# Transformer block with two attention kinds and product-key expert feed-forward

A Trainium2 kernel in raw Bass, and a series of changes to it. Each change is traced through the code, then its result is given.

Weight chunks stream through four `raw` slots on the sync queue; ScalarE makes a `hi` part, VectorE the `lo` remainder, and TensorE sums the products of the split parts in PSUM. One `body` function on each of these three engines walks the same chunks and phases (`qk`, `v`, `gate`, `oa`, `ob`, `out`, `pq`, `u`; `down` has loops of its own), with ScalarE staging two chunks ahead and VectorE one. Parts of attention, gating, expert ranking and normalisation run as `after` callbacks inside those loops. SBUF buffers are placed by hand in one slab and reused between phases. Ordering across engines is by explicit semaphores such as `lo_ready`, `chunk_used`, `block_summed` and `merged_lo`, some of which start above zero so that the first waits pass.

## The inputs

The reference program's inputs, by name, type and shape:

~~~text
x: float32 [1, 256, 2048]
rel_bias: float32 [32, 20]
norm_mix_g: float32 [1, 2048]
w_in: float32 [1, 2048, 10240]
sink_a: float32 [1, 8]
w_oa: float32 [1, 1024, 2048]
w_ob: float32 [1, 512, 2048]
w_out: float32 [1, 2048, 2048]
norm_ffn_g: float32 [1, 2048]
peer_wq: float32 [1, 2048, 2048]
peer_keys: float32 [1, 8, 2, 128, 128]
peer_u: float32 [1, 16384, 2048]
peer_v: float32 [1, 16384, 2048]
norm_final_g: float32 [2048]
~~~

## The kernel

This version passes the check below. Parts that the changes do not touch are left out, as marked.

~~~python
from contextlib import ExitStack
import numpy as np
import concourse.bass as bass
from concourse import mybir
F32 = mybir.dt.float32
F32R = mybir.dt.float32r
BF16 = mybir.dt.bfloat16
U32 = mybir.dt.uint32
ALU = mybir.AluOpType
ACT = mybir.ActivationFunctionType
AX = mybir.AxisListType
P = 128
T = 256
TT = T // P
D = 2048
KT = D // P
HD = 128
A_Q, A_KV = 8, 2
A_GROUP = A_Q // A_KV
B_G, B_S = 3, 4
B_H = B_G * B_S
HEADS = A_Q + B_H
B_PATTERNS = ((128, 1), (512, 4), (2048, 16))
N_BUCKETS, MAX_DISTANCE = 32, 1024
SCALE = HD ** -0.5
PH, NK, TOPK = 8, 128, 16
HC = 2 * PH
EPS = 1e-6
NEG = -1e30
LOWEST = -3.0e38
CW = 1024
RAW, LOS = 4, 2
BODY = 4
N_QK, N_V, N_GATE = A_Q + B_H + A_KV + B_H, A_KV + B_H, 2 * KT
CHUNKS = {"qk": 2 * N_QK, "v": 2 * N_V, "gate": 2 * N_GATE, "oa": KT, "ob": KT // 2,
          "out": 2 * KT, "pq": 2 * HC, "u": 2 * NK, "down": 2 * NK}
BLOCKS = {"qk": N_QK, "v": N_V, "gate": N_GATE, "oa": KT, "ob": KT, "out": KT, "pq": HC, "u": NK}
# ... lines 38 to 43 left out
N_CHUNKS = _c
N_BIAS = 384
N_DELTA = 512
N_ROWS = N_BUCKETS + 1 + B_G
# ... lines 48 to 63 left out
def head_kinds():
    kinds = np.zeros((1 + B_G, HEADS), np.float32)
    kinds[0, :A_Q] = 1.0
    for g in range(B_G):
        kinds[1 + g, A_Q + g * B_S:A_Q + (g + 1) * B_S] = 1.0
    return kinds
class Steps:
    def __init__(self, eng, sem):
        self.eng, self.sem, self.base, self.n, self.it, self.per = eng, sem, 0, 0, None, 0
    def loop(self, it, per):
        self.it, self.per, self.n = it, per, 0
    def end_loop(self, count):
        assert self.n == self.per, (self.n, self.per)
        self.base += self.per * count
        self.it, self.n = None, 0
    def did(self, ins):
        ins.then_inc(self.sem, 1)
        self.n += 1
        return ins
    def wait(self):
        at = self.base + self.n
        self.eng.wait_ge(self.sem, at if self.it is None else self.it * self.per + at)
    def flat(self):
        self.base += self.n
        self.n = 0
def build(nc, A, out):
    with ExitStack() as ctx:
        def sem(name):
            return ctx.enter_context(nc.semaphore(name))
        total = nc.sbuf_bytes_remaining // 32 * 32 - 32
        ctx.enter_context(nc.sbuf_tensor("slab", [P, total], mybir.dt.uint8))
        base = nc.sbuf_base - total
        KB = 1024
        RING, MOVE = base, base + 40 * KB
        ARENA = MOVE + 32 * KB
        MISC = ARENA + 128 * KB
        end = base + total
        def at(name, off, shape, dt=F32):
            return nc.alloc_sbuf_tensor_at(name, shape, dt, offset=off)
# ... lines 103 to 107 left out
        def small(name, shape, dt=F32):
            n = int(np.prod(shape[1:])) * 4
            t = at(name, misc[0], shape, dt)
            misc[0] += -(-n // 32) * 32
            assert misc[0] <= end, name
            return t
# ... lines 114 to 180 left out
        x2 = at("x2", MOVE + 14 * KB, [P, TT, D])
        zero = at("zero", MOVE + 30 * KB, [P, 512], BF16)
        g_final = at("g_final", ARENA, [P, D])
        squares = at("squares", ARENA + 8 * KB, [P, D])
        y = at("y", ARENA + 16 * KB, [P, TT, D])
        ps = [ctx.enter_context(nc.psum_tensor(f"ps{i}", [P, 512], F32)) for i in range(8)]
        line_dram = nc.dram_tensor("line_scratch", [HEADS * N_DELTA], F32)
        x1_dram = nc.dram_tensor("x1_scratch", [P, TT * D], F32)
        small_in, x_in, keys_in, x_again_in, bias_in = sem("small_in"), sem("x_in"), sem("keys_in"), sem("x_again_in"), sem("bias_in")
        raw_landed = [sem(f"raw_landed{i}") for i in range(RAW)]
        hi_ready = sem("hi_ready")
        lo_ready = sem("lo_ready")
        chunk_used = sem("chunk_used")
        upper_ready = sem("upper_ready")
        block_summed = sem("block_summed")
        dve_step, act_step = sem("dve_step"), sem("act_step")
        consts = sem("consts")
        settled = sem("settled")
        line_sum, line_ready, line_out = sem("line_sum"), sem("line_ready"), sem("line_out")
        bias_flipped, bias_ready = sem("bias_flipped"), sem("bias_ready")
        sq_ready, ssq_ready, ssq_sum = sem("sq_ready"), sem("ssq_ready"), sem("ssq_sum")
        inv_ready, root_ready = sem("inv_ready"), sem("root_ready")
        norm_ready, norm_hi, move_ready = sem("norm_ready"), sem("norm_hi"), sem("move_ready")
        vt_turned, vn_ready = sem("vt_turned"), sem("vn_ready")
        q_staged, v_staged = sem("q_staged"), sem("v_staged")
        scores_done, max_ready, exp_done, prob_ready = (
            sem("scores_done"), sem("max_ready"), sem("exp_done"), sem("prob_ready"))
        prob_turned, prob_copied, pv_done, o_ready = (
            sem("prob_turned"), sem("prob_copied"), sem("pv_done"), sem("o_ready"))
        att_hi, att_ready = sem("att_hi"), sem("att_ready")
        sig_ready, merged_ready, merged_hi, merged_lo = (
            sem("sig_ready"), sem("merged_ready"), sem("merged_hi"), sem("merged_lo"))
        x1_ready, x1_sq, sq_added = sem("x1_ready"), sem("x1_sq"), sem("sq_added")
        x1_turned, x1_copied, x1_out = sem("x1_turned"), sem("x1_copied"), sem("x1_out")
# ... lines 215 to 226 left out
        def flat(ap):
            return ap.rearrange("p a t -> p (a t)")
        def pick1(t, i):
            return flat(t[:, bass.ds(i, 1), :])
        @block.sync
        def _(sp):
            def load(name, it, s, first=False):
                c = CHUNK0[name] + BODY * it + s
                if not first:
                    sp.wait_ge(lo_ready, c - RAW + 1)
                src = A["w_" + name][bass.ds(BODY * it + s, 1), :, :].rearrange("a p n -> p (a n)")
                sp.dma_start(raw[s][:], src).then_inc(raw_landed[s], 16)
            sp.dma_start(x_t[:], A["x_t"]).then_inc(x_in, 16)
            for s in range(BODY):
                load("qk", 0, s, first=True)
            sp.dma_start(g_mix[:], A["g_mix"]).then_inc(small_in, 16)
            sp.dma_start(g_ffn[:], A["g_ffn"]).then_inc(small_in, 16)
            sp.dma_start(ident[:], A["ident"]).then_inc(small_in, 16)
            sp.dma_start(flip[:], A["flip"]).then_inc(small_in, 16)
            sp.dma_start(rows_sb[:], A["bias_rows"]).then_inc(small_in, 16)
            sp.dma_start(table_sb[0:N_BUCKETS, :], A["rel_bias"]).then_inc(small_in, 16)
            sp.dma_start(table_sb[N_BUCKETS:N_ROWS, :], A["head_kinds"]).then_inc(small_in, 16)
            sp.dma_start(sinks[:], spread(A["sink_a"], A_Q)).then_inc(small_in, 16)
            sp.wait_ge(line_ready, 1)
            sp.dma_start(line_dram.ap().rearrange("(h m) -> h m", h=HEADS), line_sb[:]).then_inc(line_out, 16)
            sp.wait_ge(line_out, 16)
            sp.dma_start(hankel[:], slant(line_dram)).then_inc(bias_in, 16)
            with sp.Fori(1, CHUNKS["qk"] // BODY) as it:
                for s in range(BODY):
                    load("qk", it, s)
            for name in ("v", "gate", "oa", "ob"):
                with sp.Fori(0, CHUNKS[name] // BODY) as it:
                    for s in range(BODY):
                        load(name, it, s)
                if name == "oa":
                    sp.wait_ge(att_ready, 1)
                    sp.dma_start(x_again[:], A["x_t"]).then_inc(x_again_in, 16)
            with sp.Fori(0, CHUNKS["out"] // BODY) as it:
                for s in range(BODY):
                    load("out", it, s)
            for s in range(BODY):
                load("pq", 0, s)
            sp.wait_ge(merged_lo, KT + 2)
            sp.dma_start(keys_sb[:], A["keys"]).then_inc(keys_in, 16)
            sp.wait_ge(x1_copied, 8)
            sp.dma_start(x1_dram.ap(), x1_nat[:].rearrange("p a d -> p (a d)")).then_inc(x1_out, 16)
            with sp.Fori(1, CHUNKS["pq"] // BODY) as it:
                for s in range(BODY):
                    load("pq", it, s)
            with sp.Fori(0, CHUNKS["u"] // BODY) as it:
                for s in range(BODY):
                    load("u", it, s)
            for s in range(BODY):
                load("down", 0, s)
            sp.wait_ge(x1_out, 16)
            sp.wait_ge(move_free, 1)
            sp.dma_start(x2[:].rearrange("p a d -> p (a d)"), x1_dram.ap()).then_inc(x2_in, 16)
            with sp.Fori(1, CHUNKS["down"] // BODY // 2) as it:
                for s in range(BODY):
                    load("down", it, s)
            sp.wait_ge(act_lo_ready, 40)
            sp.dma_start(g_final[:], spread(A["g_final"], D)).then_inc(g_final_in, 16)
            with sp.Fori(CHUNKS["down"] // BODY // 2, CHUNKS["down"] // BODY) as it:
                for s in range(BODY):
                    load("down", it, s)
            for tt in range(TT):
                sp.wait_ge(y_ready, tt + 1)
# ... lines 294 to 296 left out
        def _(pool):
# ... lines 298 to 313 left out
            nc.gpsimd.iota(iota16[:], [[1, TOPK]], base=0, channel_multiplier=0,
                           allow_small_or_imprecise_dtypes=True).then_inc(iota_ready, 1)
            pool.wait_ge(move_free, 1)
            nc.gpsimd.iota(iota128[:], [[1, P]], base=0, channel_multiplier=0,
                           allow_small_or_imprecise_dtypes=True).then_inc(iota_ready, 1)
            nc.gpsimd.memset(zero[:], 0.0).then_inc(zero_ready, 1)
        @block.scalar
        def _(a):
            def hi_of(cb, it, s):
                slot = s % RAW
                a.wait_ge(raw_landed[slot], it * 16 + (cb // 4 + s // 4) * 16 + 16)
                a.wait_ge(chunk_used, it * BODY + cb + s + 1)
                nc.scalar.copy(hi[slot][:], raw[slot][:]).then_inc(hi_ready, 1)
            def upper_of(b, bank, used):
                a.wait_ge(chunk_used, used + RAW)
                a.wait_ge(block_summed, b + 1)
                nc.scalar.copy(upper[bank][:], ps[bank][:, T:2 * T]).then_inc(upper_ready, 1)
            def body(name, it, after=None):
                c0, b0 = CHUNK0[name], BLOCK0[name]
                for s in range(BODY):
                    hi_of(c0, it, s + 2)
                    if name == "oa":
                        upper_of(it * 4 + b0 + s, s % 2, it * BODY + c0 + s + 1)
                    elif name == "ob":
                        for e in range(2):
                            upper_of(it * 8 + b0 + 2 * s + e, e, it * BODY + c0 + s + 1)
                            if after:
                                after(it, 2 * s + e)
                        continue
                    elif s % 2:
                        upper_of(it * 2 + b0 + s // 2, s // 2, it * BODY + c0 + s + 1)
                    if after:
                        after(it, s)
# ... lines 347 to 353 left out
            a.wait_ge(line_sum, 1)
            nc.scalar.copy(line_sb[:], ps[6][0:HEADS, :]).then_inc(line_ready, 1)
            a.wait_ge(inv_ready, 1)
            nc.scalar.activation(rstd[:], work[:], ACT.Sqrt).then_inc(root_ready, 1)
# ... lines 358 to 360 left out
            for h in range(HEADS):
                a.wait_ge(bias_flipped, h + 1)
                nc.scalar.copy(bias[:, h, :], ps[6 + h % 2][:, 0:N_BIAS]).then_inc(bias_ready, 1)
            with a.Fori(0, CHUNKS["qk"] // BODY) as it:
                body("qk", it)
# ... lines 366 to 374 left out
            def heads_a(h, s):
                if s == 0:
                    a.wait_ge(max_ready, h + 1)
                    for u in range(2):
                        nc.scalar.activation(prob[:, u, 0, :], prob[:, u, 0, :], ACT.Exp, bias=stat[:, u:u + 1],
                                             accum_out=stat[:, 2 + u:3 + u]).then_inc(exp_done, 1)
                    nc.scalar.activation(stat[:, 4:6], stat[:, 0:2], ACT.Exp, bias=sinks[:, bass.ds(h, 1)]
                                         ).then_inc(exp_done, 1)
                if s == 2:
                    a.wait_ge(prob_turned, h + 2)
                    nc.scalar.copy(prob_t[:, 0, :, :], ps[3][:].rearrange("p (k q) -> p k q", k=TT)).then_inc(prob_copied, 1)
                if s == 3:
                    a.wait_ge(pv_done, h + 1)
                    nc.scalar.copy(pick1(qk, h), ps[5][:, 0:T]).then_inc(o_ready, 1)
# ... lines 389 to 411 left out
            def gate_a(it, s):
                n = it * 4 + s
                a.wait_ge(merged_ready, n + 1)
                nc.scalar.activation(sig[s % 2][:], pick1(gates, n), ACT.Sigmoid).then_inc(sig_ready, 1)
            with a.Fori(0, CHUNKS["oa"] // BODY) as it:
                body("oa", it, gate_a)
            def gate_b(it, s):
                n = it * 8 + s
                a.wait_ge(merged_ready, n + KT + 1)
                nc.scalar.activation(sig[s % 2][:], pick1(gates, n + KT), ACT.Sigmoid).then_inc(sig_ready, 1)
                a.wait_ge(merged_ready, n + KT + 3)
                nc.scalar.copy(move[:, bass.ds(n, 1), 0:T].rearrange("p a t -> p (a t)"), merged[s % 2][:]
                               ).then_inc(merged_hi, 1)
            with a.Fori(0, CHUNKS["ob"] // BODY) as it:
                body("ob", it, gate_b)
            def square(it, s):
                if s % 2:
                    n = it * 2 + s // 2
                    a.wait_ge(x1_ready, n + 1)
                    a.wait_ge(sq_added, n + 1)
                    nc.scalar.activation(sq1[s // 2][:], pick1(x1, n), ACT.Square).then_inc(x1_sq, 1)
# ... lines 433 to 439 left out
            for q in range(4):
                a.wait_ge(norm_ready, KT + 4 * q + 4)
                nc.scalar.copy(move[:, 4 * q:4 * q + 4, 0:T], h2[:, 4 * q:4 * q + 4, :]).then_inc(norm_hi, 1)
            def keep_scores(it, s):
# ... lines 444 to 458 left out
            def gelu(it, s):
                if s % 2:
                    j = it * 2 + s // 2
                    a.wait_ge(block_summed, j + BLOCK0["u"] + 3)
                    nc.scalar.activation(pick1(act, j), upper[s // 2][:], ACT.Gelu).then_inc(act_ready, 1)
# ... lines 464 to 469 left out
            UR = TT * PH
# ... lines 471 to 478 left out
            def act_hi_of(j, r):
                a.wait_ge(chunk_used, j * 2 + CHUNK0["down"] - 2 + RAW)
                nc.scalar.copy(act_hi[r][:], pick1(act, j)).then_inc(act_hi_ready, 1)
            a.wait_ge(gated, T // 4 + 2)
            act_hi_of(0, 0)
            def down(it, last=False):
                c0 = CHUNK0["down"]
                for s in range(BODY):
                    if not (last and s >= 2):
                        hi_of(c0, it, s + 2)
                    if s % 2 == 0 and not (last and s == 2):
                        act_hi_of(it * 2 + s // 2 + 1, (s // 2 + 1) % 2)
            with a.Fori(0, CHUNKS["down"] // BODY - 1) as it:
                down(it)
            down(CHUNKS["down"] // BODY - 1, last=True)
            a.wait_ge(down_done, 1)
            for tt in range(TT):
# ... lines 496 to 502 left out
        def _(v):
            me = Steps(v, dve_step)
            did, wait = me.did, me.wait
            def lo_of(cb, it, s):
                v.wait_ge(hi_ready, it * BODY + cb + s + 1)
                v.wait_ge(chunk_used, it * BODY + cb + s - LOS + 1 + RAW)
                nc.vector.tensor_tensor(lo[s % LOS][:], raw[s % RAW][:], hi[s % RAW][:].bitcast(F32), ALU.subtract
                                        ).then_inc(lo_ready, 1)
            def sum_of(b, bank, dst):
                v.wait_ge(upper_ready, b + 1)
                nc.vector.tensor_tensor(dst, ps[bank][:, 0:T], upper[bank][:], ALU.add).then_inc(block_summed, 1)
# ... lines 514 to 522 left out
                wait()
            def normed(src, dst, g, n0):
                for k in range(KT):
                    nc.vector.scalar_tensor_tensor(out=dst[:, k, :], in0=src[:, k, :], scalar=g[:, k:k + 1],
                                                   in1=rstd[:], op0=ALU.mult, op1=ALU.mult).then_inc(norm_ready, 1)
                for q in range(4):
                    v.wait_ge(norm_hi, 4 * n0 + q + 1)
                    nc.vector.tensor_tensor(move[:, 4 * q:4 * q + 4, T:2 * T], dst[:, 4 * q:4 * q + 4, :],
                                            move[:, 4 * q:4 * q + 4, 0:T].bitcast(F32), ALU.subtract).then_inc(move_ready, 1)
            def settle():
                v.sem_inc(settled, 1)
            def body(name, it, after=None):
                for s in range(BODY):
                    lo_of(CHUNK0[name], it, s + 1)
                    if after:
                        after(it, s)
            v.sem_inc(block_summed, 2)
            v.sem_inc(top_ready, 2)
            v.sem_inc(merged_ready, 2)
            v.sem_inc(merged_lo, 2)
            v.sem_inc(sq_added, 2)
            v.sem_inc(gated, 2)
            nc.vector.memset(ones[:], 1.0).then_inc(consts, 1)
            v.wait_ge(sq_ready, 1)
            nc.vector.tensor_reduce(ssq[:], x_sq[:].rearrange("p k t -> p t k"), AX.X, ALU.add).then_inc(ssq_ready, 1)
            v.wait_ge(ssq_sum, 1)
            did(nc.vector.tensor_scalar(mean[:], ps[5][:, 0:T], 1.0 / D, EPS, ALU.mult, ALU.add))
            wait()
            rsqrt_of(mean[:], work[:], rstd[:], 1)
            v.wait_ge(small_in, 16 * 8)
            normed(x_t, x_sq, g_mix, 0)
            did(nc.vector.tensor_scalar(neg_sinks[:], sinks[:], -1.0, None, ALU.mult))
            lo_of(0, 0, 0)
            me.flat()
            def keep_qk(it, s):
                if s % 2:
                    n = it * 2 + s // 2
                    sum_of(n + BLOCK0["qk"], s // 2, pick1(qk, n))
            with v.Fori(0, CHUNKS["qk"] // BODY) as it:
                body("qk", it, keep_qk)
            def keep_vt(it, s):
                if s % 2:
                    n = it * 2 + s // 2
                    v.wait_ge(vt_turned, n + 1)
                    sum_of(n + BLOCK0["v"], s // 2, v_t[s // 2][:])
            with v.Fori(0, CHUNKS["v"] // BODY) as it:
                body("v", it, keep_vt)
            def biased(h, g, u, bank, off):
                did(nc.vector.scalar_tensor_tensor(
                    out=prob[:, u, g, :], in0=ps[bank][:, u * T:(u + 1) * T], scalar=SCALE,
                    in1=flat(bias[:, bass.ds(h, 1), off:off + T]), op0=ALU.mult, op1=ALU.add))
            def keep_gate(it, s):
                if s % 2:
                    n = it * 2 + s // 2
                    sum_of(n + BLOCK0["gate"], s // 2, pick1(gates, n))
            def divided(n, w):
                did(nc.vector.reciprocal(stat[:, 6:8], stat[:, 2:4]))
                wait()
                for u in range(2):
                    nc.vector.tensor_scalar(prob[:, u, 0:w, :], prob[:, u, 0:w, :], stat[:, 6 + u:7 + u], None, ALU.mult
                                            ).then_inc(prob_ready, 1)
            v.wait_ge(bias_ready, HEADS)
            with v.Fori(0, A_Q) as h:
                me.loop(h, 5)
                def heads_a(it, s):
                    if s == 0:
                        v.wait_ge(scores_done, h + 2)
                        v.wait_ge(prob_turned, h + 1)
                        for u in range(2):
                            biased(h, 0, u, 2, P - u * P)
                        wait()
                        did(nc.vector.tensor_reduce(stat[:, 0:2], prob[:, :, 0, :], AX.X, ALU.max, negate=True))
                        wait()
                        nc.vector.tensor_scalar(stat[:, 0:2], stat[:, 0:2], neg_sinks[:, bass.ds(h, 1)], None, ALU.min
                                                ).then_inc(max_ready, 1)
                    if s == 1:
                        v.wait_ge(exp_done, h * 3 + 3)
                        did(nc.vector.tensor_tensor(stat[:, 2:4], stat[:, 2:4], stat[:, 4:6], ALU.add))
                        wait()
                        divided(h, 1)
                    keep_gate(it, s)
                body("gate", h, heads_a)
            me.end_loop(A_Q)
            with v.Fori(0, B_S) as s4:
                me.loop(s4, 7)
                def heads_b(half):
                    def f(it, s):
# ... lines 610 to 615 left out
                        if half == 0 and s == 2:
                            wait()
                            nc.vector.tensor_reduce(stat[:, 0:2], prob[:], AX.XY, ALU.max, negate=True).then_inc(max_ready, 1)
                        if half == 1 and s == 0:
                            v.wait_ge(exp_done, s4 * 2 + 3 * A_Q + 2)
# ... lines 621 to 634 left out
                    v.wait_ge(block_summed, n + BLOCK0["oa"] + 3)
                    v.wait_ge(sig_ready, n + 1)
                    nc.vector.tensor_tensor(pick1(gates, n), merged[e][:], sig[e][:], ALU.mult).then_inc(merged_ready, 1)
                body("oa", it, gate_a)
            with v.Fori(0, CHUNKS["ob"] // BODY) as it:
                me.loop(it, 2 * BODY)
                def gate_b(it, s):
                    for e in range(2):
                        n = it * 8 + (2 * s + e)
                        v.wait_ge(merged_lo, n + 1)
                        sum_of(n + BLOCK0["ob"], e, merged[e][:])
                        v.wait_ge(block_summed, n + BLOCK0["ob"] + 3)
                        v.wait_ge(sig_ready, n + KT + 1)
                        did(nc.vector.tensor_tensor(merged[e][:], merged[e][:], sig[e][:], ALU.mult))
                        wait()
                        nc.vector.tensor_tensor(merged[e][:], merged[e][:], pick1(gates, n), ALU.add).then_inc(merged_ready, 1)
                    for e in range(2):
                        n = it * 8 + (2 * s + e)
                        v.wait_ge(merged_hi, n + 1)
                        nc.vector.tensor_tensor(move[:, bass.ds(n, 1), T:2 * T].rearrange("p a t -> p (a t)"), merged[e][:],
                                                move[:, bass.ds(n, 1), 0:T].rearrange("p a t -> p (a t)").bitcast(F32),
                                                ALU.subtract).then_inc(merged_lo, 1)
                body("ob", it, gate_b)
            me.end_loop(CHUNKS["ob"] // BODY)
# ... lines 659 to 678 left out
            with v.Fori(0, CHUNKS["pq"] // BODY) as it:
                me.loop(it, 16)
                def rank(it, s):
                    if s % 2:
                        n = it * 2 + s // 2
                        v.wait_ge(key_scores, n + 1)
                        sum_of(n + BLOCK0["pq"], s // 2, query[s // 2][:])
                    if s == 3:
                        for e in range(2):
                            n = it * 2 + e
                            v.wait_ge(score_ready, n + 3)
                            v.wait_ge(top_kept, n + 1)
                            top, idx, sc = top_now[e], idx_now[e], score[e]
                            settle()
                            for tt in range(TT):
                                did(nc.vector.max(top[:, tt, 0:8], sc[:, tt, :]))
                            wait()
                            settle()
                            for tt in range(TT):
                                did(nc.vector.match_replace(score_b[:, tt, :], top[:, tt, 0:8], sc[:, tt, :], LOWEST))
                            for tt in range(TT):
                                did(nc.vector.max_index(idx[:, tt, 0:8], top[:, tt, 0:8], sc[:, tt, :]))
                            wait()
                            settle()
                            for tt in range(TT):
                                did(nc.vector.max(top[:, tt, 8:16], score_b[:, tt, :]))
                            wait()
                            settle()
                            nc.vector.max_index(idx[:, 0, 8:16], top[:, 0, 8:16], score_b[:, 0, :])
                            nc.vector.max_index(idx[:, 1, 8:16], top[:, 1, 8:16], score_b[:, 1, :]).then_inc(top_ready, 1)
                body("pq", it, rank)
            me.end_loop(CHUNKS["pq"] // BODY)
            def keep_u(it, s):
                if s % 2:
                    j = it * 2 + s // 2
                    sum_of(j + BLOCK0["u"], s // 2, upper[s // 2][:])
            v.wait_ge(iota_ready, 1)
            v.wait_ge(top_kept, HC + 2)
            with v.Fori(0, TT * PH) as it:
                me.loop(it, 16)
                halves = top_s[:].rearrange("p t h c k -> p (t h) c k")
                rows = top_i[:].rearrange("p t h c k -> p (t h) c k")
                def best(it, s):
                    if s == 0:
                        a = halves[:, bass.ds(it, 1), 0, :].rearrange("p a k -> p (a k)").unsqueeze(2).to_broadcast([P, TOPK, TOPK])
                        b = halves[:, bass.ds(it, 1), 1, :].rearrange("p a k -> p (a k)").unsqueeze(1).to_broadcast([P, TOPK, TOPK])
                        did(nc.vector.tensor_tensor(cand[:].rearrange("p (a b) -> p a b", a=TOPK), a, b, ALU.add))
                        wait()
                        settle()
                        did(nc.vector.max(best_s[:, 0:8], cand[:]))
                        wait()
                        settle()
                        did(nc.vector.match_replace(cand_b[:], best_s[:, 0:8], cand[:], LOWEST))
                    if s == 1:
                        did(nc.vector.max_index(best_j[:, 0:8], best_s[:, 0:8], cand[:]))
                        did(nc.vector.tensor_scalar(soft_s[:, 0:1], best_s[:, 0:1], -1.0, None, ALU.mult))
                        wait()
                        settle()
                        nc.vector.max(best_s[:, 8:16], cand_b[:]).then_inc(best_ready, 1)
                        v.wait_ge(best_ready, it + 1)
                    if s == 2:
                        did(nc.vector.max_index(best_j[:, 8:16], best_s[:, 8:16], cand_b[:]))
                        wait()
                        did(nc.vector.tensor_scalar(half_u[:, 0, :], best_j[:], 4, None, ALU.logical_shift_right))
                        did(nc.vector.tensor_scalar(half_u[:, 1, :], best_j[:], 15, None, ALU.bitwise_and))
                        wait()
                        did(nc.vector.tensor_copy(half_f[:], half_u[:]))
# ... lines 746 to 764 left out
                def pick_found(t, it):
                    return t[:].rearrange("p t (h k) -> p (t h) k", k=TOPK)[:, bass.ds(it, 1), :].rearrange("p a k -> p (a k)")
                def one(c):
                    return nc.vector.tensor_tensor(pick[:], half_f[:, c, :].unsqueeze(2).to_broadcast([P, TOPK, TOPK]),
                                                   iota16[:].unsqueeze(1).to_broadcast([P, TOPK, TOPK]), ALU.is_equal)
                def own(it, c):
                    r = rows[:, bass.ds(it, 1), c, :].rearrange("p a k -> p (a k)").unsqueeze(1).to_broadcast([P, TOPK, TOPK])
                    return nc.vector.tensor_tensor(pick_b[:], pick[:], r, ALU.mult)
                def put(it, c, dst):
                    return nc.vector.tensor_reduce(pick_found(dst, it), pick_b[:], AX.X, ALU.add)
# ... lines 775 to 781 left out
            def gated_of(it, r):
                v.wait_ge(gates_spread, 2 * it + (r + 3))
                a4 = act[:, :, bass.ds(8 * it + 4 * r, 4)].rearrange("p j u -> p u j")
                nc.vector.tensor_tensor(a4, a4, ps[r][:].rearrange("p (u j) -> p u j", u=4), ALU.mult).then_inc(gated, 1)
# ... lines 786 to 801 left out
            def act_lo_of(j, r):
                v.wait_ge(act_hi_ready, j + 1)
                nc.vector.tensor_tensor(act_lo[r][:], pick1(act, j), act_hi[r][:].bitcast(F32), ALU.subtract
                                        ).then_inc(act_lo_ready, 1)
            v.wait_ge(gated, T // 4 + 2)
            act_lo_of(0, 0)
            def down(it, last=False):
                for s in range(BODY):
                    if not (last and s == 3):
                        lo_of(CHUNK0["down"], it, s + 1)
                    if s % 2 == 0 and not (last and s == 2):
                        act_lo_of(it * 2 + (s // 2 + 1), (s // 2 + 1) % 2)
# ... lines 814 to 827 left out
            for tt in range(TT):
                nc.vector.scalar_tensor_tensor(out=y[:, tt, :], in0=x2[:, tt, :], scalar=stat[:, 4 + tt:5 + tt],
                                               in1=g_final[:], op0=ALU.mult, op1=ALU.mult).then_inc(y_ready, 1)
        @block.tensor
        def _(pe):
            def products(slot, lslot, items):
                for n, (bank, col, m, first, last) in enumerate(items):
                    def high():
                        return nc.tensor.matmul(ps[bank][:], hi[slot][:, col:col + P], m, start=first, stop=last)
                    def low():
                        return nc.tensor.matmul(ps[bank][:, 0:T], lo[lslot][:, col:col + P], m[:, 0:T], start=False,
                                                stop=False, skip_group_check=True)
                    if last:
                        low()
                        ins = high()
                    else:
                        high()
                        ins = low()
                ins.then_inc(chunk_used, 1)
            def body(name, it, src=move, after=None):
                c0, b0 = CHUNK0[name], BLOCK0[name]
                for s in range(BODY):
                    if name == "oa":
                        b = it * 4 + (b0 + s)
                        items = [(s % 2, k * P, src[:, k, :], k == 0, k == 7) for k in range(8)]
                    elif name == "ob":
                        b = it * 8 + (b0 + 2 * s)
                        items = [(e, (4 * e + k) * P, src[:, A_Q + k, :], k == 0, k == 3) for e in range(2) for k in range(4)]
                    else:
                        b = it * 2 + (b0 + s // 2)
                        half = s % 2
                        items = [(s // 2, k * P, src[:, 8 * half + k, :], half == 0 and k == 0, half == 1 and k == 7)
                                 for k in range(8)]
                    pe.wait_ge(lo_ready, it * BODY + (c0 + s + 1))
                    if name in ("oa", "ob") or s % 2 == 0:
                        pe.wait_ge(block_summed, b + (2 if name == "ob" else 1))
                    products(s % RAW, s % LOS, items)
                    if after:
                        after(it, s)
            pe.sem_inc(chunk_used, RAW)
            pe.sem_inc(vt_turned, 2)
            pe.sem_inc(scores_done, 1)
            pe.sem_inc(prob_turned, 1)
            pe.sem_inc(key_scores, 2)
            pe.sem_inc(gates_spread, 2)
            pe.wait_ge(consts, 1)
            pe.wait_ge(ssq_ready, 1)
            nc.tensor.matmul(ps[5][:, 0:T], ones[:], ssq[:], start=True, stop=True).then_inc(ssq_sum, 1)
            pe.wait_ge(small_in, 16 * 8)
            nc.tensor.matmul(ps[6][0:HEADS, :], table_sb[:], rows_sb[:], start=True, stop=True).then_inc(line_sum, 1)
            pe.wait_ge(bias_in, 16)
            pe.wait_ge(line_ready, 1)
            for h in range(HEADS):
                if h >= 2:
                    pe.wait_ge(bias_ready, h - 1)
                nc.tensor.matmul(ps[6 + h % 2][:, 0:N_BIAS], flip[:], hankel[:, h, :], start=True, stop=True
                                 ).then_inc(bias_flipped, 1)
            pe.wait_ge(move_ready, 4)
            with pe.Fori(0, CHUNKS["qk"] // BODY) as it:
                body("qk", it)
            def turn_v(it, s):
                for e in ((0,) if s == 2 else (1,) if s == 3 else ()):
                    n = it * 2 + e
                    pe.wait_ge(block_summed, n + (BLOCK0["v"] + 3))
                    pe.wait_ge(vn_ready, n + 1)
                    for tt in range(TT):
                        ins = nc.tensor.transpose(ps[6 + e][:, tt * P:(tt + 1) * P], v_t[e][:, tt * P:(tt + 1) * P], ident[:])
                    ins.then_inc(vt_turned, 1)
            pe.wait_ge(line_ready, 1)
            with pe.Fori(0, CHUNKS["v"] // BODY) as it:
                body("v", it, after=turn_v)
            def scores(n, q, k, banks):
                pe.wait_ge(q_staged, n + 1)
                for g in range(q):
                    for u in range(2):
                        ins = nc.tensor.matmul(ps[banks + g][:, u * T:(u + 1) * T], q_now[:, g, u * P:(u + 1) * P], k(g),
                                               start=True, stop=True)
                ins.then_inc(scores_done, 1)
            def turn_p(n, groups, bank):
                pe.wait_ge(prob_ready, n * 2 + 2)
                for g in range(groups):
                    for k in range(TT):
                        for u in range(2):
                            ins = nc.tensor.transpose(ps[bank + g][:, k * T + u * P:k * T + (u + 1) * P],
                                                      prob[:, u, g, k * P:(k + 1) * P], ident[:])
                ins.then_inc(prob_turned, 1)
            def times_v(n, copied, groups, val):
                pe.wait_ge(prob_copied, copied)
                pe.wait_ge(o_ready, n + 1)
                for g in range(groups):
                    for k in range(TT):
                        ins = nc.tensor.matmul(ps[5][:, 0:T], val(g, k), prob_t[:, g, k, :], start=g == 0 and k == 0,
                                               stop=g == groups - 1 and k == TT - 1)
                ins.then_inc(pv_done, 1)
            pe.wait_ge(vn_ready, N_V + 2)
            for kv in range(A_KV):
                with pe.Fori(kv * A_GROUP, (kv + 1) * A_GROUP) as h:
                    def heads_a(it, s):
                        if s == 1:
                            turn_p(h, 1, 3)
# ... lines 928 to 931 left out
                def heads_b(it, s):
                    if s == 1:
                        turn_p(s4 + A_Q, B_G, 2)
                scores(s4 + A_Q, B_G, lambda g: pick1(qk, s4 + (A_Q + B_H + A_KV + g * B_S)), 2)
                body("gate", s4 * 2 + A_Q)
                body("gate", s4 * 2 + (A_Q + 1), after=heads_b)
                pe.wait_ge(v_staged, s4 * 2 + 2)
                times_v(s4 + A_Q, s4 * B_G + (A_Q + B_G), B_G, lambda g, k: v_now[:, k, g, :])
            pe.wait_ge(att_ready, 1)
            with pe.Fori(0, CHUNKS["oa"] // BODY) as it:
                body("oa", it, att)
            with pe.Fori(0, CHUNKS["ob"] // BODY) as it:
                body("ob", it, att)
            pe.wait_ge(merged_lo, KT + 2)
            with pe.Fori(0, CHUNKS["out"] // BODY) as it:
                body("out", it)
            pe.wait_ge(sq_added, KT + 2)
            nc.tensor.matmul(ps[5][:, 0:T], ones[:], ssq[:], start=True, stop=True).then_inc(ssq_sum, 1)
            for n in range(8):
                if n >= 2:
                    pe.wait_ge(x1_copied, n - 1)
                for k in range(4):
                    ins = nc.tensor.transpose(ps[6 + n % 2][:, k * P:(k + 1) * P],
                                              x1[:, n % 4 * 4 + k, n // 4 * P:(n // 4 + 1) * P], ident[:])
                ins.then_inc(x1_turned, 1)
            pe.wait_ge(move_ready, 8)
            pe.wait_ge(keys_in, 16)
            pe.wait_ge(x1_copied, 8)
            def score_keys(it, s):
                for e in ((0,) if s == 2 else (1,) if s == 3 else ()):
# ... lines 962 to 964 left out
                    for tt in range(TT):
                        ins = nc.tensor.matmul(ps[6 + e][:, tt * NK:(tt + 1) * NK], query[e][:, tt * P:(tt + 1) * P],
                                               pick1(keys_sb, n), start=True, stop=True)
                    ins.then_inc(key_scores, 1)
            with pe.Fori(0, CHUNKS["pq"] // BODY) as it:
                body("pq", it, after=score_keys)
# ... lines 971 to 973 left out
            for n, t in enumerate((found_i, found_j, found_g)):
                for tt in range(TT):
                    ins = nc.tensor.transpose(ps[5 + n][:, tt * P:(tt + 1) * P], t[:, tt, :], ident[:])
                ins.then_inc(found_turned, 1)
            with pe.Fori(TT * PH, CHUNKS["u"] // BODY) as it:
                body("u", it)
            pe.drain().then_inc(move_free, 1)
            pe.wait_ge(block_summed, BLOCK0["u"] + BLOCKS["u"] + 2)
            with pe.Fori(0, T // 8) as it:
                for r in range(2):
# ... lines 984 to 986 left out
                    for u in range(4):
                        ins = nc.tensor.matmul(ps[r][:, u * P:(u + 1) * P], one_i[r][:, u, :], one_j[r][:, u, :],
                                               start=True, stop=True)
                    ins.then_inc(gates_spread, 1)
            pe.wait_ge(zero_ready, 1)
            pe.wait_ge(gated, T // 4 + 2)
            pe.wait_ge(experts_ready, 3)
            for b in range(8):
                nc.tensor.matmul(ps[b][:], zero[:, 0:P], zero[:], start=True, stop=False)
            with pe.Fori(0, CHUNKS["down"] // BODY) as it:
                for s in range(BODY):
                    r = s // 2
                    pe.wait_ge(lo_ready, it * BODY + (CHUNK0["down"] + s + 1))
                    if s % 2 == 0:
                        pe.wait_ge(act_lo_ready, it * 2 + (r + 1))
                    for tt in range(TT):
                        for a, w in ((act_hi[r], hi[s]), (act_hi[r], lo[s % LOS]), (act_lo[r], hi[s])):
                            for c in range(2):
                                ins = nc.tensor.matmul(ps[4 * tt + 2 * (s % 2) + c][:], a[:, tt * P:(tt + 1) * P],
                                                       w[:, c * 512:(c + 1) * 512], start=False, stop=False,
                                                       skip_group_check=True)
                    ins.then_inc(chunk_used, 1)
            for b in range(8):
                ins = nc.tensor.matmul(ps[b][:], zero[:, 0:P], zero[:], start=False, stop=True)
            ins.then_inc(down_done, 1)
def spread(ap, n):
    return bass.AP(ap.tensor, 0, [[0, P], [1, n]])
def slant(line):
    return bass.AP(line, 0, [[1, P], [N_DELTA, HEADS], [1, N_BIAS]])
def columns(w, order=None):
    k, n = w.shape
    b = w.reshape(k // P, P, n // P, P).transpose(2, 1, 0, 3)
    if order is not None:
# ... lines 1020 to 1026 left out
def kernel(**inputs):
# ... lines 1028 to 1033 left out
    qa, ka, va, qb, kb, vb, rest = np.split(order, np.cumsum([aq, akv, akv, b, b, b]))
    x_t = np.ascontiguousarray(f["x"][0].reshape(T, KT, P).transpose(2, 1, 0))
    arrays = {
        "x_t": x_t,
        "g_mix": np.ascontiguousarray(f["norm_mix_g"][0].reshape(KT, P).T),
        "g_ffn": np.ascontiguousarray(f["norm_ffn_g"][0].reshape(KT, P).T),
        "g_final": f["norm_final_g"],
        "ident": np.eye(P, dtype=np.float32),
        "flip": np.ascontiguousarray(np.eye(P, dtype=np.float32)[::-1]),
        "bias_rows": bias_rows(),
        "head_kinds": head_kinds(),
# ... lines 1045 to 1058 left out
    aps = {k: nc.dram_tensor(k, a.shape, F32, kind="ExternalInput").ap() for k, a in arrays.items()}
    out = nc.dram_tensor("out", [T, D], F32, kind="ExternalOutput").ap()
# ... lines 1061 to 1064 left out
~~~

## The check

Each version is built for the chip and then run in the instruction-level simulator with its race detector on. The run must end, and the outputs must be finite and agree with the reference within bounds. A version can fail by a data race (a PSUM bank conflict among them), a semaphore race, a deadlock, NaN or inf, wrong values, a read of memory that it has not written, or a refusal by the build. The simulator fills memory that was never written with NaN and refuses most reads of bytes that still belong to an earlier tile.

## Change 1, to the kernel above

~~~diff
--- before.py
+++ after.py
@@ -195,7 +195,6 @@
         block_summed = sem("block_summed")
         dve_step, act_step = sem("dve_step"), sem("act_step")
         consts = sem("consts")
-        settled = sem("settled")
         line_sum, line_ready, line_out = sem("line_sum"), sem("line_ready"), sem("line_out")
         bias_flipped, bias_ready = sem("bias_flipped"), sem("bias_ready")
         sq_ready, ssq_ready, ssq_sum = sem("sq_ready"), sem("ssq_ready"), sem("ssq_sum")
@@ -266,7 +265,7 @@
                     load("out", it, s)
             for s in range(BODY):
                 load("pq", 0, s)
-            sp.wait_ge(merged_lo, KT + 2)
+            sp.wait_ge(merged_lo, KT)
             sp.dma_start(keys_sb[:], A["keys"]).then_inc(keys_in, 16)
             sp.wait_ge(x1_copied, 8)
             sp.dma_start(x1_dram.ap(), x1_nat[:].rearrange("p a d -> p (a d)")).then_inc(x1_out, 16)
@@ -529,8 +528,6 @@
                     v.wait_ge(norm_hi, 4 * n0 + q + 1)
                     nc.vector.tensor_tensor(move[:, 4 * q:4 * q + 4, T:2 * T], dst[:, 4 * q:4 * q + 4, :],
                                             move[:, 4 * q:4 * q + 4, 0:T].bitcast(F32), ALU.subtract).then_inc(move_ready, 1)
-            def settle():
-                v.sem_inc(settled, 1)
             def body(name, it, after=None):
                 for s in range(BODY):
                     lo_of(CHUNK0[name], it, s + 1)
@@ -539,7 +536,6 @@
             v.sem_inc(block_summed, 2)
             v.sem_inc(top_ready, 2)
             v.sem_inc(merged_ready, 2)
-            v.sem_inc(merged_lo, 2)
             v.sem_inc(sq_added, 2)
             v.sem_inc(gated, 2)
             nc.vector.memset(ones[:], 1.0).then_inc(consts, 1)
@@ -641,7 +637,8 @@
                 def gate_b(it, s):
                     for e in range(2):
                         n = it * 8 + (2 * s + e)
-                        v.wait_ge(merged_lo, n + 1)
+                        if s:
+                            v.wait_ge(merged_lo, n - 1)
                         sum_of(n + BLOCK0["ob"], e, merged[e][:])
                         v.wait_ge(block_summed, n + BLOCK0["ob"] + 3)
                         v.wait_ge(sig_ready, n + KT + 1)
@@ -689,21 +686,17 @@
                             v.wait_ge(score_ready, n + 3)
                             v.wait_ge(top_kept, n + 1)
                             top, idx, sc = top_now[e], idx_now[e], score[e]
-                            settle()
                             for tt in range(TT):
                                 did(nc.vector.max(top[:, tt, 0:8], sc[:, tt, :]))
                             wait()
-                            settle()
                             for tt in range(TT):
                                 did(nc.vector.match_replace(score_b[:, tt, :], top[:, tt, 0:8], sc[:, tt, :], LOWEST))
                             for tt in range(TT):
                                 did(nc.vector.max_index(idx[:, tt, 0:8], top[:, tt, 0:8], sc[:, tt, :]))
                             wait()
-                            settle()
                             for tt in range(TT):
                                 did(nc.vector.max(top[:, tt, 8:16], score_b[:, tt, :]))
                             wait()
-                            settle()
                             nc.vector.max_index(idx[:, 0, 8:16], top[:, 0, 8:16], score_b[:, 0, :])
                             nc.vector.max_index(idx[:, 1, 8:16], top[:, 1, 8:16], score_b[:, 1, :]).then_inc(top_ready, 1)
                 body("pq", it, rank)
@@ -724,16 +717,13 @@
                         b = halves[:, bass.ds(it, 1), 1, :].rearrange("p a k -> p (a k)").unsqueeze(1).to_broadcast([P, TOPK, TOPK])
                         did(nc.vector.tensor_tensor(cand[:].rearrange("p (a b) -> p a b", a=TOPK), a, b, ALU.add))
                         wait()
-                        settle()
                         did(nc.vector.max(best_s[:, 0:8], cand[:]))
                         wait()
-                        settle()
                         did(nc.vector.match_replace(cand_b[:], best_s[:, 0:8], cand[:], LOWEST))
                     if s == 1:
                         did(nc.vector.max_index(best_j[:, 0:8], best_s[:, 0:8], cand[:]))
                         did(nc.vector.tensor_scalar(soft_s[:, 0:1], best_s[:, 0:1], -1.0, None, ALU.mult))
                         wait()
-                        settle()
                         nc.vector.max(best_s[:, 8:16], cand_b[:]).then_inc(best_ready, 1)
                         v.wait_ge(best_ready, it + 1)
                     if s == 2:
@@ -942,7 +932,7 @@
                 body("oa", it, att)
             with pe.Fori(0, CHUNKS["ob"] // BODY) as it:
                 body("ob", it, att)
-            pe.wait_ge(merged_lo, KT + 2)
+            pe.wait_ge(merged_lo, KT)
             with pe.Fori(0, CHUNKS["out"] // BODY) as it:
                 body("out", it)
             pe.wait_ge(sq_added, KT + 2)
@@ -1007,7 +997,7 @@
                                                        skip_group_check=True)
                     ins.then_inc(chunk_used, 1)
             for b in range(8):
-                ins = nc.tensor.matmul(ps[b][:], zero[:, 0:P], zero[:], start=False, stop=True)
+                ins = nc.tensor.matmul(ps[b][:], zero[:, 0:P], zero[:], start=False, stop=True, skip_group_check=True)
             ins.then_inc(down_done, 1)
 def spread(ap, n):
     return bass.AP(ap.tensor, 0, [[0, P], [1, n]])
~~~

The change removes `settled` and `settle()`, starts `merged_lo` at zero with adjusted or skipped waits, and adds `skip_group_check=True` to the closing matmuls. Two things are to be checked: whether the `merged_lo` waits guard every reuse of `merged[e]` and every read of `move`, and whether each `max`, `match_replace` and `max_index` sees its inputs complete through `dve_step` alone.

`merged_lo` now counts subtractions from zero. For `s` of 1 to 3, `n - 1` is reached by subtractions 0 to n - 2, the last reader of `merged[e]`. Both `KT` waits, 16, cover all sixteen blocks of `move`. But `CHUNKS["ob"]` is 8, so the loop makes two passes, and `if s:` also skips the wait at n = 8. There `sum_of` waits on `upper_ready`. ScalarE issued that copy behind its copy of block 7, which waited for `merged_ready` at 7 + 16 + 3 = 26, or 2 + 16 + 8: the add of block 7. The subtraction of block 6, reading `merged[0]`, is VectorE's next instruction after that add and stays uncovered.

In the ranking code `settle()` only increments. `did` counts eight steps for each `e`, 16 a pass, and a `wait()`, or for the second `max` of `best` the wait on `best_ready`, stands between each producer and its consumer in `rank` and `best`, so those chains hold.

At the pass boundary block 8's `sum_of` writes `merged[0]` with no completed wait on block 6's subtraction, a data race.

Verdict: it fails with a data race.

Result: the version failed with a data race.

~~~text
RaceCondition: Single-core race (core 0)
WRITE(merged0_96) without proper synchronization with prior op READ(merged0_96) which is DVE instruction #458, but this WRITE is only synchronized with DVE instructions through #457.
Prior Instruction I-2703 : DVE TensorTensor out=[dt.float32r@move_59_set:R[DVE_tmp_2714][[8192, 128], [1, 256]]] in=[dt.float32@merged0_96_set:[[256, 128], [1, 256]], dt.float32@move_59_set:R[DVE_tmp_2708][[8192, 128], [1, 256]]] op=AluOpType.subtract  update:S[merged_lo]++1
Current Instruction I-2428 : DVE TensorTensor wait:S[upper_ready]>=R[DVE_tmp_2425] out=[dt.float32@merged0_96_set:[[256, 128], [1, 256]]] in=[dt.float32@ps0_set:[[512, 128], [1, 256]], dt.float32@upper0_60_set:[[256, 128], [1, 256]]] op=AluOpType.add  update:S[block_summed]++1
  F
~~~

## Change 2, to the kernel above

~~~diff
--- before.py
+++ after.py
@@ -195,7 +195,6 @@
         block_summed = sem("block_summed")
         dve_step, act_step = sem("dve_step"), sem("act_step")
         consts = sem("consts")
-        settled = sem("settled")
         line_sum, line_ready, line_out = sem("line_sum"), sem("line_ready"), sem("line_out")
         bias_flipped, bias_ready = sem("bias_flipped"), sem("bias_ready")
         sq_ready, ssq_ready, ssq_sum = sem("sq_ready"), sem("ssq_ready"), sem("ssq_sum")
@@ -529,8 +528,6 @@
                     v.wait_ge(norm_hi, 4 * n0 + q + 1)
                     nc.vector.tensor_tensor(move[:, 4 * q:4 * q + 4, T:2 * T], dst[:, 4 * q:4 * q + 4, :],
                                             move[:, 4 * q:4 * q + 4, 0:T].bitcast(F32), ALU.subtract).then_inc(move_ready, 1)
-            def settle():
-                v.sem_inc(settled, 1)
             def body(name, it, after=None):
                 for s in range(BODY):
                     lo_of(CHUNK0[name], it, s + 1)
@@ -689,21 +686,17 @@
                             v.wait_ge(score_ready, n + 3)
                             v.wait_ge(top_kept, n + 1)
                             top, idx, sc = top_now[e], idx_now[e], score[e]
-                            settle()
                             for tt in range(TT):
                                 did(nc.vector.max(top[:, tt, 0:8], sc[:, tt, :]))
                             wait()
-                            settle()
                             for tt in range(TT):
                                 did(nc.vector.match_replace(score_b[:, tt, :], top[:, tt, 0:8], sc[:, tt, :], LOWEST))
                             for tt in range(TT):
                                 did(nc.vector.max_index(idx[:, tt, 0:8], top[:, tt, 0:8], sc[:, tt, :]))
                             wait()
-                            settle()
                             for tt in range(TT):
                                 did(nc.vector.max(top[:, tt, 8:16], score_b[:, tt, :]))
                             wait()
-                            settle()
                             nc.vector.max_index(idx[:, 0, 8:16], top[:, 0, 8:16], score_b[:, 0, :])
                             nc.vector.max_index(idx[:, 1, 8:16], top[:, 1, 8:16], score_b[:, 1, :]).then_inc(top_ready, 1)
                 body("pq", it, rank)
@@ -724,16 +717,13 @@
                         b = halves[:, bass.ds(it, 1), 1, :].rearrange("p a k -> p (a k)").unsqueeze(1).to_broadcast([P, TOPK, TOPK])
                         did(nc.vector.tensor_tensor(cand[:].rearrange("p (a b) -> p a b", a=TOPK), a, b, ALU.add))
                         wait()
-                        settle()
                         did(nc.vector.max(best_s[:, 0:8], cand[:]))
                         wait()
-                        settle()
                         did(nc.vector.match_replace(cand_b[:], best_s[:, 0:8], cand[:], LOWEST))
                     if s == 1:
                         did(nc.vector.max_index(best_j[:, 0:8], best_s[:, 0:8], cand[:]))
                         did(nc.vector.tensor_scalar(soft_s[:, 0:1], best_s[:, 0:1], -1.0, None, ALU.mult))
                         wait()
-                        settle()
                         nc.vector.max(best_s[:, 8:16], cand_b[:]).then_inc(best_ready, 1)
                         v.wait_ge(best_ready, it + 1)
                     if s == 2:
@@ -942,7 +932,7 @@
                 body("oa", it, att)
             with pe.Fori(0, CHUNKS["ob"] // BODY) as it:
                 body("ob", it, att)
-            pe.wait_ge(merged_lo, KT + 2)
+            pe.wait_ge(merged_lo, KT)
             with pe.Fori(0, CHUNKS["out"] // BODY) as it:
                 body("out", it)
             pe.wait_ge(sq_added, KT + 2)
~~~

The change removes the `settled` semaphore with all `settle()` calls, and lowers TensorE's wait on `merged_lo` before the `out` loop from `KT + 2` to `KT`. Two things are to be checked: whether the `dve_step` waits alone order the `max`, `match_replace` and `max_index` chains, and whether every `out` matmul reads its blocks of `move` after `gate_b` has written them.

`settle()` holds one `v.sem_inc(settled, 1)`; every use that the diff deletes is an increment, none a wait. What stays is `did`, which adds one to `dve_step` at completion, and `wait()`, which asks for every step counted so far. In `rank` each `e` counts two `max`, two `match_replace`, two `max_index` and two `max`, so 16 a pass, and a `wait()` precedes each group that reads the one before. In `best` a `wait()` follows the `cand` add and the first `max` and precedes the second `max`, whose result is awaited through `best_ready`. Each input is complete.

`merged_lo` starts at 2, so 16 shows subtractions 0 to 13. The first `out` chunk, `half` 0, reads blocks 0 to 7 of `move`. The second reads 8 to 15 and first waits for `lo_ready` at `c0` + 2. VectorE's `ob` loop issues `lo_of` only through `out` chunk 0, so chunk 1's follows the last `gate_b`. The Trainium skill's page "PSUM — Partial Sum Buffer" calls VectorE's queue strict FIFO, so subtractions 14 and 15 run ahead of it.

Verdict: it passes the check.

Result: the version passed the check.

## Change 3, on top of change 2

~~~diff
--- before.py
+++ after.py
@@ -265,7 +265,7 @@
                     load("out", it, s)
             for s in range(BODY):
                 load("pq", 0, s)
-            sp.wait_ge(merged_lo, KT + 2)
+            sp.wait_ge(merged_lo, KT)
             sp.dma_start(keys_sb[:], A["keys"]).then_inc(keys_in, 16)
             sp.wait_ge(x1_copied, 8)
             sp.dma_start(x1_dram.ap(), x1_nat[:].rearrange("p a d -> p (a d)")).then_inc(x1_out, 16)
@@ -275,12 +275,10 @@
             with sp.Fori(0, CHUNKS["u"] // BODY) as it:
                 for s in range(BODY):
                     load("u", it, s)
-            for s in range(BODY):
-                load("down", 0, s)
             sp.wait_ge(x1_out, 16)
             sp.wait_ge(move_free, 1)
             sp.dma_start(x2[:].rearrange("p a d -> p (a d)"), x1_dram.ap()).then_inc(x2_in, 16)
-            with sp.Fori(1, CHUNKS["down"] // BODY // 2) as it:
+            with sp.Fori(0, CHUNKS["down"] // BODY // 2) as it:
                 for s in range(BODY):
                     load("down", it, s)
             sp.wait_ge(act_lo_ready, 40)
@@ -932,7 +930,7 @@
                 body("oa", it, att)
             with pe.Fori(0, CHUNKS["ob"] // BODY) as it:
                 body("ob", it, att)
-            pe.wait_ge(merged_lo, KT)
+            pe.wait_ge(merged_lo, KT + 2)
             with pe.Fori(0, CHUNKS["out"] // BODY) as it:
                 body("out", it)
             pe.wait_ge(sq_added, KT + 2)
~~~

The change lowers the sync queue's `merged_lo` wait to `KT`, restores TensorE's to `KT + 2`, and issues the first `down` loads after the `x2` transfer. Two things are to be checked: whether the bytes of `keys_sb` are free when its transfer starts, and whether TensorE can reach the `move_free` increment while no `down` chunk has been loaded.

`sp.wait_ge(merged_lo, KT)` follows four `load("pq", 0, s)` on its queue. The last waits for `lo_ready` at `CHUNK0["pq"]`, 216 by the sum of `CHUNKS`. `lo_of` of chunk 215 waits for `chunk_used` at 215 - 2 + 1 + 4 = 218; less the initial 4, that is 214 products, through chunk 213 in the `out` loop. TensorE enters that loop past `pe.wait_ge(merged_lo, KT + 2)`, 2 plus all sixteen subtractions. The transfer into `keys_sb` thus starts behind the same sixteen as a wait for 18 would demand, and its bytes are as free.

`move_free` rises at `pe.drain()` behind the `u` loop, whose last pass, 63, uses chunks 252 to 255. ScalarE issues `hi_of` 255 and the `upper_of` of block 126 at `s` 1, then stops at `s` 2 for `down` chunk 0. VectorE sums block 126 at `s` 1, issues `lo_of` 255 at `s` 2 and stops at `s` 3. TensorE's `block_summed` waits reach only block 125, summed in pass 62. TensorE therefore finishes, `x2` is fetched, and the `down` loads release both engines.

Verdict: it passes the check.

Result: the version passed the check.

## Change 4, to the kernel above

~~~diff
--- before.py
+++ after.py
@@ -266,7 +266,7 @@
                     load("out", it, s)
             for s in range(BODY):
                 load("pq", 0, s)
-            sp.wait_ge(merged_lo, KT + 2)
+            sp.wait_ge(merged_lo, KT)
             sp.dma_start(keys_sb[:], A["keys"]).then_inc(keys_in, 16)
             sp.wait_ge(x1_copied, 8)
             sp.dma_start(x1_dram.ap(), x1_nat[:].rearrange("p a d -> p (a d)")).then_inc(x1_out, 16)
~~~

The sync queue's wait on `merged_lo` before the transfer into `keys_sb` is lowered from `KT + 2` to `KT`. Two things are to be checked: whether no engine still accesses the bytes of `keys_sb` under an earlier buffer when the transfer starts, and whether the `lo_ready` waits in `load("pq", 0, s)` imply that `gate_b` has finished its last two blocks.

`merged_lo` starts at 2 and rises once per subtraction, so 16 by itself shows blocks 0 to 13 and leaves 14 and 15 open. The kernel above starts the transfer into `keys_sb` at 18. The bytes are as free here if the sync queue cannot arrive while the count is 16 or 17, and what stands ahead on that queue is `load("pq", 0, s)` for `s` 0 to 3.

The last of those has `c` at `CHUNK0["pq"]` + 3 and waits for `lo_ready` at `c - RAW + 1`, which is `CHUNK0["pq"]`: 216 by the sum of `CHUNKS`. The 216th `lo_of`, chunk 215, itself waits for `chunk_used` at 215 - LOS + 1 + RAW = 218. With the initial 4 that means 214 finished products, through chunk 213. Chunks 184 to 215 belong to `out`, and TensorE enters that loop only past its own `pe.wait_ge(merged_lo, KT + 2)`. All sixteen subtractions are therefore complete before the fourth `pq` load is issued. The lowered wait finds 18 already there, and the transfer starts no earlier.

Verdict: it passes the check.

Result: the version passed the check.
